# A change to a kernel

A Trainium2 kernel in Tile. Each change is traced through the code before it is run; then its result is given, and at the end why.

## The inputs

From the reference program:

~~~python
D_MODEL = 1024
BATCH = 1
SEQ = 512
DEPTH = 1
MIX_WIDTH = D_MODEL
NSA_WIDTH = MIX_WIDTH // 2
NSA_HEAD_DIM = 64
NSA_HEADS = NSA_WIDTH // NSA_HEAD_DIM
NSA_KV_HEADS = 2
NSA_GROUP = NSA_HEADS // NSA_KV_HEADS
NSA_KV_WIDTH = NSA_KV_HEADS * NSA_HEAD_DIM
CMP_STRIDE = 16
CMP_BLOCK = 2 * CMP_STRIDE
CMP_HIDDEN = 4 * NSA_HEAD_DIM
SEL_BLOCK = 64
N_SELECT = 16
WINDOW = 512
Q_BLOCK = 128
FORCED_SCORE = 1.0e4
MLSTM_WIDTH = MIX_WIDTH - NSA_WIDTH
MLSTM_HEADS = 4
MLSTM_V_DIM = MLSTM_WIDTH // MLSTM_HEADS
MLSTM_QK_DIM = MLSTM_V_DIM // 2
MLSTM_QK_WIDTH = MLSTM_HEADS * MLSTM_QK_DIM
MLSTM_CHUNK = 64
CONV_WIDTH = 4
REL_BUCKETS = 32
REL_MAX_DISTANCE = 128
MEM_TOKENS = 256
XATTN_HEADS = 4
XATTN_HEAD_DIM = D_MODEL // XATTN_HEADS
D_FF = -(-8 * D_MODEL // (3 * 256)) * 256
NORM_EPS = 1e-6
NEG_INF = -1.0e30
IN_WIDTH = sum(IN_SIZES)
IN_OFFSETS = tuple(int(o) for o in np.cumsum(IN_SIZES)[:-1])
DEPTH_2 = 2
N_A = DEPTH_2 // 2
N_B = DEPTH_2 - N_A
N_HEADS = 16
def setup_inputs(seed=0):
    out = dict(first_inputs(seed))
    for name, value in second_inputs(seed + 1).items():
        if name != "x":
            out[name + "_2"] = value
    return out
def setup_inputs(seed=0):
    import zlib
    import numpy as np
    out = dict(_drawn_inputs(seed))
    spreads = {}
    factors = {'cmp_pos_k': 8.0,
     'cmp_pos_v': 6.615,
     'conv_b': 5.522,
     'mlstm_norm': 3.57,
     'mix_norm_post': 3.404,
     'xattn_norm_pre': 4.263,
     'mem_norm': 2.747,
     'xattn_norm_post': 4.194,
     'ffn_norm_pre': 3.757,
     'ffn_norm_post': 5.925,
     'ffn1_norm_2': 8.0,
     'mix_norm_2': 8.0,
     'ffn2_norm_2': 8.0,
     'conv_b_pw1_2': 59.51,
     'conv_b_dw_2': 53.205,
     'conv_ln_g_2': 45.592,
     'conv_ln_b_2': 64.0,
     'conv_b_pw2_2': 61.584,
     'kv_norm_2': 26.468,
     'final_norm_2': 8.698}
    for name, (base, spread) in spreads.items():
        noise = np.random.default_rng([zlib.crc32(name.encode()), seed]).standard_normal(out[name].shape)
        drawn = base * np.exp(spread * noise) if base else spread * noise
        out[name] = __import__('jax').numpy.asarray(drawn.astype(out[name].dtype))
    for name, factor in factors.items():
        out[name] = (out[name] * factor).astype(out[name].dtype)
    return out
~~~

## The kernel

This version passes the check below. Parts that the changes do not touch are left out, as marked.

~~~python
import math
from contextlib import ExitStack
import numpy as np
import concourse.bass as bass
import concourse.tile as tile
from concourse import mybir
from concourse._compat import with_exitstack
F32 = mybir.dt.float32
F32R = mybir.dt.float32r
AF = mybir.ActivationFunctionType
ALU = mybir.AluOpType
P = 128
S = 512
D = 1024
KT = D // P
NT = S // P
DFF = 2816
FT = DFF // P
FH = FT // 2
MEM = 256
NEG = -1.0e30
FLOOR = 1.0e29
NSA_H = 8
BUCKETS = 32
CMP_N = 31
BW = 640
WB = (3, 4)
LAG = 3
XORDER = "Q0 Q1 Q2 P3 Q3 P4 S0 P5 S1 V0 Q4 Q5 P6 S2 V1 Q6 P7 Q7 S3 V2 V3"
WHOLE = slice(0, S)
HALVES = (slice(0, S // 2), slice(S // 2, S))
VECS = [
    ("mix_norm_pre", 8), ("mix_norm_post", 8), ("xattn_norm_pre", 8), ("mem_norm", 8),
    ("xattn_norm_post", 8), ("ffn_norm_pre", 8), ("ffn_norm_post", 8),
    ("ffn1_norm_0", 8), ("ffn1_norm_1", 8), ("mix_norm_0", 8), ("mix_norm_1", 8),
# ... lines 36 to 44 left out
VW = _o
@with_exitstack
def kernel_body(ctx: ExitStack, tc: tile.TileContext, t: dict, out: bass.AP, stop=None):
    nc = tc.nc
    const = ctx.enter_context(tc.tile_pool(name="const", bufs=1))
    act_p = ctx.enter_context(tc.tile_pool(name="act_p", bufs=1))
    wp = ctx.enter_context(tc.tile_pool(name="wp", bufs=3))
    dramp = ctx.enter_context(tc.tile_pool(name="dramp", bufs=1, space=bass.MemoryType.DRAM))
    uid = [0]
    def nm(s):
        uid[0] += 1
        return f"{s}_{uid[0]}"
    psum = ctx.enter_context(tc.tile_pool(name="psum", bufs=1, space=bass.MemoryType.PSUM))
    banks = {"mm": 2, "sc": 3, "tr": 2, "po": 1}
    turn = {"mm": ["mm", "tr", "mm", "tr", "po"], "at": ["sc"]}
    def ps_tile(tag):
        return psum.tile([P, 512], F32, tag=tag, bufs=banks[tag], name=nm(tag))
    def next_tile(kind):
        turn[kind].append(turn[kind].pop(0))
        return ps_tile(turn[kind][-1])
    def mm_tile():
        return next_tile("mm")
    def at_tile():
        return next_tile("at")
    def f32(ap):
        return ap.bitcast(F32)
    nhalf = const.tile([P, 4], F32, name="nhalf")
    nc.gpsimd.memset(nhalf, -0.5)
    nc.scalar.activation(const.tile([P, 4], F32, name="warm0"), nhalf, AF.Copy)
    vec = const.tile([P, VW], F32, name="vec")
    nc.scalar.dma_start(vec, t["vecs"])
    def load_x():
        xa = act_p.tile([P, KT, S], F32, name=nm("x"), tag="x")
        return xa, [xa[:, j] for j in range(KT)]
# ... lines 79 to 81 left out
    for j in range(KT):
        nc.sync.dma_start(x[j], t["xT"][j * P : (j + 1) * P, :])
        if j == KT - 2:
            w_next.append(wp.tile([P, D], F32, tag="wraw", bufs=WB[0], name="w_next"))
            nc.sync.dma_start(w_next[0], t["w_in_f"][1])
        if j == 0:
            w_first = wp.tile([P, D], F32, tag="wraw", bufs=WB[0], name="w_first")
# ... lines 89 to 91 left out
    ident = const.tile([P, P], F32, name="ident")
    nc.sync.dma_start(ident, t["ident"])
    tri = const.tile([P, P], F32, name="tri")
    nc.sync.dma_start(tri, t["tri"])
    t_strict = const.tile([P, P], F32, name="t_strict")
    nc.sync.dma_start(t_strict, t["tri_strict"])
    ones = const.tile([P, P], F32, name="ones")
    nc.vector.memset(ones, 1.0)
    def v(name, j):
        o = VOFF[name] + j
        return vec[:, o : o + 1]
# ... lines 103 to 116 left out
    def load_w(ap, width, raw=None, pieces=1, hp=1):
        if raw is None:
            raw = wp.tile([P, width], F32, tag="wraw", bufs=WB[0], name=nm("wraw"))
            nc.sync.dma_start(raw, ap)
        hi = wp.tile([P, width], F32R, tag="whi", bufs=WB[1], name=nm("whi"))
        lo = wp.tile([P, width], F32R, tag="wlo", bufs=WB[1], name=nm("wlo"))
        split(raw, hi, lo, pieces=pieces, hp=hp)
        return hi, lo
    def mm3(ps, lh, ll, rh, rl, start, stop):
        nc.tensor.matmul(ps, lh, rh, start=start, stop=False)
        nc.tensor.matmul(ps, lh, rl, start=False, stop=False)
        nc.tensor.matmul(ps, ll, rh, start=False, stop=stop)
    chain = []
    pe_order = ExitStack()
    def tick():
        if chain:
            chain[0][0] -= 1
            if chain[0][0] == 0:
                chain.pop(0)[1]()
    def order_pe():
        pe_order.enter_context(tc.manual_schedule(engines={mybir.EngineType.PE}))
    def free_pe():
        while chain:
            chain.pop(0)[1]()
        pe_order.close()
    def proj(ps, w, xs, ts=WHOLE):
        projs([(ps, w)], xs, ts)
    def projs(sets, xs, ts):
        for k in range(KT):
            sl = slice(k * P, (k + 1) * P)
            for ps, (hi, lo) in sets:
                mm3(ps[:, ts], hi[:, sl], lo[:, sl], xs[k][0][:, ts], xs[k][1][:, ts], k == 0, k == KT - 1)
                tick()
    def square_acc(src, j, state, ts=WHOLE, apart=False, eng=nc.gpsimd):
        if j == KT - 1 and apart:
            if "last" not in state:
                state["last"] = act_p.tile([P, S], F32, tag="sqlast", name=nm("sqlast"))
            nc.scalar.activation(state["last"][:, ts], src[:, ts], AF.Square)
            return
        sq = act_p.tile([P, S], F32, tag="sq", bufs=2, name=nm("sq"))
        nc.scalar.activation(sq[:, ts], src[:, ts], AF.Square)
        if j == 0:
            state["first"] = sq
        elif j == 1:
            state["acc"] = act_p.tile([P, S], F32, tag="sqacc", name=nm("sqacc"))
            eng.tensor_tensor(state["acc"][:, ts], state["first"][:, ts], sq[:, ts], ALU.add)
        else:
            eng.tensor_tensor(state["acc"][:, ts], state["acc"][:, ts], sq[:, ts], ALU.add)
    def inv_rms(state, eps=1e-6, ts=WHOLE, psum_only=False):
        if not state:
            for j in range(KT):
                square_acc(x[j], j, state, eng=nc.vector)
        sums = rms_sums(state, eps, ts)
        rt, pb = rms_rows(sums, ts)
        if psum_only:
            return rt, pb
        rb = act_p.tile([P, S], F32, tag="rb", bufs=2, name=nm("rb"))[:, : ts.stop - ts.start]
        nc.vector.tensor_copy(rb, pb)
        return rt, rb
    def rms_sums(state, eps, ts):
        n = (ts.stop - ts.start) // P
        pr = at_tile()
        accs = [state[k] for k in ("acc", "last") if k in state]
        for a, acc in enumerate(accs):
            for i in range(n):
                c = ts.start + i * P
                nc.tensor.matmul(pr[:, 4 * a + i : 4 * a + i + 1], acc[:, c : c + P], ones[:, 0:1], start=True, stop=True)
        ms = act_p.tile([P, 4], F32, tag="ms", bufs=2, name=nm("ms"))
        nc.vector.tensor_scalar(ms[:, :n], pr[:, :n], 1.0 / D, eps, ALU.mult, ALU.add)
        if len(accs) == 2:
            nc.vector.scalar_tensor_tensor(ms[:, :n], pr[:, 4 : 4 + n], 1.0 / D, ms[:, :n], ALU.mult, ALU.add)
        rt = act_p.tile([P, 4], F32, tag="rt", bufs=3, name=nm("rt"))
        nc.gpsimd.tensor_tensor(rt[:, :n], ms[:, :n], nhalf[:, :n], ALU.pow)
        return rt
    def rms_rows(rt, ts):
        n = (ts.stop - ts.start) // P
        pb = at_tile()
        for i in range(n):
            nc.tensor.transpose(pb[:, i * P : (i + 1) * P], rt[:, i : i + 1].to_broadcast([P, P]), ident)
        return rt, pb[:, : n * P]
    def split_x(j, gname):
        h = act_p.tile([P, S], F32R, tag=f"xh{j}", name=nm(f"xh{j}"))
        lo = act_p.tile([P, S], F32R, tag=f"xl{j}", name=nm(f"xl{j}"))
        split(x[j], h, lo, v(gname, j))
        return h, lo
    def post_norm_add(y, state, nxt):
        st2, xs = {}, []
        for j in range(KT):
            xs.append([act_p.tile([P, S], F32R, tag=f"x{q}{j}", name=nm(f"x{q}{j}")) for q in "hl"])
        def step(ts):
            sums = []
            def finish():
                _, rb = rms_rows(sums[0], ts)
                with tc.manual_schedule(engines={mybir.EngineType.DVE}):
                    for i in range(KT + LAG):
                        if i < KT:
                            nc.vector.tensor_tensor(y[i][:, ts], y[i][:, ts], rb, ALU.mult)
                            nc.gpsimd.tensor_tensor(x[i][:, ts], x[i][:, ts], y[i][:, ts], ALU.add)
                        if i >= LAG:
                            j = i - LAG
                            split(x[j][:, ts], xs[j][0][:, ts], xs[j][1][:, ts], v(nxt, j))
            chain.append([5, lambda: sums.append(rms_sums(state, 1e-6, ts))])
            chain.append([5, finish])
        return xs, st2, step
    def ffn(fp, xs, st, wg, wu, wd, out_cb, head=0, tail=0, step=None):
        r = []
        def up(p, pg, pu):
            if not r:
                r.append(inv_rms(st)[1])
            rb = r[0]
            gr = fp.tile([P, S], F32, tag="gr", bufs=2, name=nm("gr"))
            nc.vector.tensor_tensor(gr, pg, rb, ALU.mult)
            nc.scalar.activation(gr, gr, AF.Silu)
            su = fp.tile([P, S], F32, tag="su", bufs=2, name=nm("su"))
            nc.vector.tensor_tensor(su, pu, rb, ALU.mult)
            nc.vector.tensor_tensor(su, su, gr, ALU.mult)
            hh = fp.tile([P, S], F32R, tag=f"hh{p}", name=nm("hh"))
            hl = fp.tile([P, S], F32R, tag=f"hl{p}", name=nm("hl"))
            split(su, hh, hl)
            return hh, hl
        def down(half, n, ws, pd, h, ts=WHOLE):
            for k in range(FH):
                hi, lo = ws[k // 6]
                sl = slice(k % 6 * P, (k % 6 + 1) * P)
                mm3(pd[:, ts], hi[:, sl], lo[:, sl], h[k][0][:, ts], h[k][1][:, ts], k == 0, k == FH - 1)
                tick()
        for half in range(2):
            h = []
            nh = 0 if half else head
            ws = [[load_w(w[n], D, pieces=4) for w in (wg, wu)] for n in range(nh)]
            pss = [(mm_tile(), at_tile()) for n in range(nh)]
            for ts in HALVES:
                for n in range(nh):
                    projs(list(zip(pss[n], ws[n])), xs, ts)
            free_pe()
            for p in range(FH):
                n = half * FH + p
                if p < nh:
                    pg, pu = pss[p]
                else:
                    g = load_w(wg[n], D)
                    u = load_w(wu[n], D)
                    pg = mm_tile()
                    proj(pg, g, xs)
                    pu = at_tile()
                    proj(pu, u, xs)
                h.append(up(p, pg, pu))
            def load_down(n):
                return [load_w(wd[half, n][:, a * P : b * P], (b - a) * P) for a, b in ((0, 6), (6, FH))]
            nt = tail if half else 0
            for n in range(KT - nt):
                pd = mm_tile() if n % 2 else at_tile()
                down(half, n, load_down(n), pd, h)
                out_cb(half, n, pd, WHOLE)
            ws = {n: load_down(n) for n in range(KT - nt, KT)}
            pds = {n: mm_tile() if n % 2 else at_tile() for n in ws}
            if nt:
                order_pe()
            for ts in HALVES:
                for n in ws:
                    down(half, n, ws[n], pds[n], h, ts)
                    out_cb(half, n, pds[n], ts)
                if nt and step:
                    step(ts)
    def linear_out(xs, w, cb, tail=0, step=None):
        for n in range(KT - tail):
            wt = load_w(w[n], D)
            ps = mm_tile() if n % 2 else at_tile()
            proj(ps, wt, xs)
            cb(n, ps, WHOLE)
        ws = {n: load_w(w[n], D) for n in range(KT - tail, KT)}
        pss = {n: mm_tile() if n % 2 else at_tile() for n in ws}
        if tail:
            order_pe()
        for ts in HALVES:
            for n in ws:
                proj(pss[n], ws[n], xs, ts)
                cb(n, pss[n], ts)
            if step:
                step(ts)
    def dump():
        for j in range(KT):
            nc.sync.dma_start(out[j * P : (j + 1) * P, :], x[j])
    def open_pool(name, side, **kw):
        st_ = ExitStack()
        return st_, st_.enter_context(tc.tile_pool(name=name, bufs=1, side=side, **kw))
    raw0 = []
    xs, st = [], {}
    for j in range(KT):
        xs.append(split_x(j, "mix_norm_pre"))
        if j == 0:
            raw0.append(load_w(None, D, w_first, 2, 2))
    yn_s, yn = open_pool("yn", "left")
    ml_s, mp = open_pool("ml", "left")
    na_s, na = open_pool("na", "right")
    cmp_s, cq = open_pool("cq", "right")
    def feat(i):
        w = raw0.pop() if raw0 else load_w(t["w_in_f"][i], D, w_next.pop() if w_next else None, 2, 2)
        ps = mm_tile()
        proj(ps, w, xs)
        return ps
    cmpx = {}
    first = [feat(0), feat(1)]
    wide = load_w(t["w_in_f"][2], D)
    with tc.issue_after(last_hi[0].ins):
        for j in range(KT):
            square_acc(x[j], j, st, apart=True, eng=nc.vector)
    bq = cq
    relb = bq.tile([BUCKETS + 1, NSA_H], F32, name="relb")
    nc.vector.memset(relb[BUCKETS : BUCKETS + 1, :], NEG)
    nc.sync.dma_start(relb[0:BUCKETS, :], t["rel_bias_T"])
    onehot = bq.tile([P, 1024], F32, tag="Xh", name="onehot")[0 : BUCKETS + 1, 0:BW]
    nc.sync.dma_start(onehot, t["onehot"])
    flip = bq.tile([P, 2, 64], F32, tag="hidT", name="flip").rearrange("p a b -> p (a b)")
    nc.sync.dma_start(flip, t["flip"])
    urow = bq.tile([P, 1024], F32, tag="Xl", name="urow")[0:NSA_H, 0:BW]
    for c in range(2):
        pb = at_tile()
        sl = slice(c * 320, (c + 1) * 320)
        nc.tensor.matmul(pb[:NSA_H, :320], relb, onehot[:, sl], start=True, stop=True)
        nc.scalar.activation(urow[:, sl], pb[:NSA_H, :320], AF.Copy)
    uscr = dramp.tile([NSA_H, BW], F32, name="uscr")
    nc.scalar.dma_start(uscr, urow)
    got = []
    order_pe()
    chain.append([3, lambda: got.append(rms_sums(st, 1e-6, WHOLE))])
    chain.append([5, lambda: got.append(rms_rows(got[0], WHOLE)[1])])
    raw0.append(wide)
# ... lines 345 to 349 left out
    rb = act_p.tile([P, S], F32, tag="rb", bufs=2, name=nm("rb"))
    nc.vector.tensor_copy(rb, got[1])
    for ps, nme in zip(first, ("kc", "vc")):
        X = cq.tile([P, 2, 544], F32, name=f"X{nme}")
# ... lines 354 to 360 left out
    gsum = mp.tile([P, S], F32, name="gsum")
    nc.vector.tensor_tensor(gsum, ps, rb, ALU.mult)
    gsig = cq.tile([32, S], F32, name="gsig")
    nc.scalar.activation(gsig, gsum[0:32], AF.Sigmoid)
    _, T = load_x()
    def bias_tile(h):
        b = uscr[h : h + 1, 0:1]
        tf = mp.tile([P, 516], F32, tag=f"smo{h % 4}", name=nm("tf"))[:, :S]
        nc.scalar.dma_start(tf, bass.AP(tensor=b.tensor, offset=b.offset, ap=[[1, P], [1, S]]))
        pf = at_tile()
        nc.tensor.matmul(pf, flip, tf, start=True, stop=True)
        nc.scalar.activation(T[h], pf, AF.Copy, scale=-1.0)
    kz = {}
    for bi, br in enumerate(("slc", "win")):
        ps = feat(3 + bi) if bi else raw4
        for kv in range(2):
            z = na.tile([P, S], F32, name=f"kz_{br}{kv}")
# ... lines 378 to 382 left out
    kcz = na.tile([P, P], F32, name="kcz")
    nc.gpsimd.memset(kcz, 0.0)
    vbd = na.tile([P, P], F32, name="vbd")
    nc.gpsimd.memset(vbd, 0.0)
    w2 = cq.tile([P, 2, 2, P], F32, name="w2")
    nc.sync.dma_start(w2, t["cmp_w2"])
    def cmp_hidden(which, nme):
        X = cmpx[nme]
        Xp = cq.tile([P, 16, 2, 32], F32, tag="Xp", name=nm("Xp"))
# ... lines 392 to 397 left out
        Xh = cq.tile([P, 16, 64], F32R, tag="Xh", name=nm("Xh"))
        Xl = cq.tile([P, 16, 64], F32R, tag="Xl", name=nm("Xl"))
        split(Xp.rearrange("p a b c -> p a (b c)"), Xh, Xl)
        ph = at_tile()
        for c in range(4):
            hi, lo = load_w(t["cmp_w1"][which, c], 1024)
# ... lines 404 to 409 left out
    def cmp_out(which, ph):
        hid = cq.tile([64, 256], F32, tag="hid", name=nm("hid"))
        nc.scalar.activation(hid, ph[:64, :256], AF.Silu)
        pt = at_tile()
        for i in range(2):
            nc.tensor.transpose(pt[:, i * 64 : (i + 1) * 64], hid[:, i * P : (i + 1) * P], ident[0:64, 0:64])
        hidT = cq.tile([P, 2, 64], F32, tag="hidT", name=nm("hidT"))
        nc.vector.tensor_copy(hidT, pt[:, 0:128].rearrange("p (i c) -> p i c", i=2))
        pc = at_tile()
        if which == 0:
            for i in range(2):
# ... lines 421 to 431 left out
    for p in range(4):
        ps = feat(5 + p)
        q = na.tile([P, S], F32, name=f"qn{p}")
# ... lines 435 to 440 left out
    ig = act_p.tile([P, S], F32, tag="sq", bufs=2, name="ig")[0:4]
    fg = act_p.tile([P, S], F32, tag="sq", bufs=2, name="fg")[0:4]
# ... lines 443 to 445 left out
    ab = act_p.tile([P, S], F32, tag="sqacc", name="ab")[0:4]
# ... lines 447 to 450 left out
    Fc = act_p.tile([P, S], F32, tag="rb", bufs=2, name="Fc")[0:4]
    nc.vector.tensor_tensor_scan(Fc, ones[0:4, 0:1].to_broadcast([4, S]), fg, 0.0, ALU.mult, ALU.add)
    nc.vector.tensor_tensor(ig, ig, Fc, ALU.subtract)
    nM = act_p.tile([P, S], F32, tag="sqlast", name="nM")
# ... lines 455 to 457 left out
    nc.vector.tensor_tensor(fg, nM[0:4], Fc, ALU.subtract)
    pg = at_tile()
    for i in range(NT):
        nc.tensor.transpose(pg[:, i * 8 : i * 8 + 4], ig[:, i * P : (i + 1) * P], ident[0:4, 0:4])
        nc.tensor.transpose(pg[:, i * 8 + 4 : i * 8 + 8], fg[:, i * P : (i + 1) * P], ident[0:4, 0:4])
    Gt = mp.tile([P, NT, 4], F32, name="Gt")
    emt = mp.tile([P, NT, 4], F32, name="emt")
# ... lines 465 to 467 left out
    gtok = na.tile([P, NT, 24], F32, name="gtok")
    pg = at_tile()
    for i in range(NT):
        nc.tensor.transpose(pg[:, i * 32 : i * 32 + 24], gsig[0:24, i * P : (i + 1) * P], ident[0:24, 0:24])
    nc.vector.tensor_copy(gtok, pg[:, 0:128].rearrange("p (i c) -> p i c", i=4)[:, :, 0:24])
    def token_tiles(chunks, wd, xs_, ntok, cb, ws=None):
        per = 1024 // wd
        ws = ws or [load_w(c, 1024) for c in chunks]
        for i in range(ntok):
            ps = mm_tile()
            ts_ = slice(i * P, (i + 1) * P)
            for k in range(KT):
                hi, lo = ws[k // per]
                sl = slice((k % per) * wd, (k % per + 1) * wd)
                mm3(ps[:, :wd], xs_[k][0][:, ts_], xs_[k][1][:, ts_], hi[:, sl], lo[:, sl], k == 0, k == KT - 1)
                tick()
            cb(i, ps[:, :wd])
    vnsa = na.tile([P, NT, 256], F32, name="vnsa")
# ... lines 486 to 489 left out
    nw_s, nw = open_pool("nw", "right")
    ymix = []
    turn["mm"] = ["mm"]
    Pc = [nw.tile([P, P], F32, name=f"Pc{i}") for i in range(NT)]
    for i in range(NT):
        nc.gpsimd.memset(Pc[i], 0.0)
    def coef(sums, h, br, floor):
        sc = nw.tile([P, NT], F32, tag="coef", bufs=4, name=nm("coef"))
        if floor:
            nc.vector.tensor_scalar(sums, sums, 1e-30, None, ALU.max)
        nc.vector.reciprocal(sc, sums)
        nc.vector.tensor_tensor(sc, sc, gtok[:, :, 3 * h + br], ALU.mult)
        return sc
    def softmax_rows(ps, bias, ptile, sm, masked):
        nmx = nw.tile([P, 1], F32, tag="nmx", bufs=8, name=nm("nmx"))
        nc.vector.tensor_tensor_reduce(masked, ps, bias, 1.0, FLOOR, ALU.add, ALU.min, nmx)
        nc.scalar.activation(ptile, masked, AF.Exp, bias=nmx, scale=-1.0, accum_out=sm)
    def nsa_cmp(p):
        heads = (p, 4 + p)
        cs_ = [nw.tile([P, NT], F32, tag=f"cs{hx}", bufs=2, name=nm("cs")) for hx in range(2)]
        for i in range(NT):
# ... lines 511 to 513 left out
            for hx, h in enumerate(heads):
                c0 = 415 - 128 * i
                msk = nw.tile([P, 32], F32, tag="cmsk", bufs=4, name=nm("cmsk"))
# ... lines 517 to 523 left out
    def nsa_cmp_out(p):
        po = ps_tile("po")
        ptc = ps_tile("tr")
        for i in range(NT):
            nc.tensor.transpose(ptc[:, i * P : (i + 1) * P], Pc[i], ident)
        PcT = nw.tile([P, S], F32, tag="PcT", name=nm("PcT"))
        nc.vector.tensor_copy(PcT, ptc)
        nc.tensor.matmul(po, vbd, PcT, start=True, stop=False)
        return po
    def nsa_scores(p, bi, hx):
        br, h = ("slc", "win")[bi], p + 4 * hx
        sums = nw.tile([P, NT], F32, tag="sums", bufs=4, name=nm("sums"))
        Ps = []
        for i in range(NT):
            L = (i + 1) * P
            sc = ps_tile("sc")
            nc.tensor.matmul(sc[:, :L], qn[p][:, i * P : (i + 1) * P], kz[br, hx][:, :L], start=True, stop=True)
            pt_ = nw.tile([P, L], F32, tag=f"P{i}", bufs=3, name=nm("P"))
# ... lines 542 to 547 left out
    def nsa_transpose(hx, Ps):
        pt = nw.tile([P, 1280], F32, tag=f"PT{hx}", name=nm("PT"))
# ... lines 550 to 563 left out
    def nsa_values(po, bi, PT):
        o = 0
        for j in range(NT):
            n = S - j * P
            for hx in range(2):
                c0 = bi * 128 + hx * 64
                nc.tensor.matmul(po[64 * hx : 64 * hx + 64, j * P :], vnsa[:, j, c0 : c0 + 64],
                                 PT[hx][:, o : o + n], start=False, stop=bi == 1 and j == NT - 1)
            o += n
    units = [(p, bi, hx) for p in range(4) for bi in range(2) for hx in range(2)]
    live, PT, po = {}, {}, None
    nsa_cmp(0)
    for u in range(len(units) + 1):
        if u < len(units):
            live[u] = nsa_scores(*units[u])
        if u:
# ... lines 580 to 583 left out
            if hx == 1:
                nsa_values(po, bi, PT)
                if bi == 1:
                    yh = yn.tile([P, S], F32R, name=f"ynh{p}")
                    yl = yn.tile([P, S], F32R, name=f"ynl{p}")
                    split(po, yh, yl)
                    ymix.append((yh, yl))
            elif bi == 1 and p < 3:
                nsa_cmp(p + 1)
    qkm = []
    for c in range(4):
        ps = feat(9 + c)
        u = mp.tile([P, 516], F32, tag="smo3", name=nm("cu"))[:, : 3 + S]
        nc.gpsimd.memset(u[:, 0:3], 0.0)
        nc.vector.tensor_tensor(u[:, 3:], ps, rb, ALU.mult)
        a = mp.tile([P, 516], F32, tag=f"smo{c % 2}", name=nm("ca"))[:, :S]
# ... lines 600 to 603 left out
        if c < 2:
            zs = []
            for hf in range(2):
                z = mp.tile([P, S], F32, name=f"qm{c}{hf}")
# ... lines 608 to 612 left out
        else:
            z = mp.tile([P, S], F32, name=f"km{c}")
            nc.scalar.activation(z, a, AF.Silu, bias=v("conv_b", c))
            qkm.append(z)
    vml = mp.tile([P, NT, 4, 130], F32, name="vml")
    nc.gpsimd.memset(vml[:, :, :, 128:130], 1.0)
    for g in range(2):
        token_tiles([t["w_in_mv"][g, c] for c in range(2)], 256, xs, NT,
                    lambda i, ps, g=g: nc.scalar.activation(
                        vml[:, i, 2 * g : 2 * g + 2, 0:128], ps.rearrange("p (h d) -> p h d", h=2), AF.Copy,
                        scale=rt[:, i : i + 1]))
    smo = []
    for h in range(4):
        ps = feat(13 + h)
        z = mp.tile([P, 516], F32, tag=f"smo{h}", name=nm("smo"))[:, :S]
        nc.vector.tensor_tensor(z, ps, rb, ALU.mult)
        smo.append(z)
    nw_s.close()
    na_s.close()
    kv_s, kvm = open_pool("kvm", "right")
    kmem = [kvm.tile([P, MEM], F32, name=f"kmem{n}") for n in range(KT)]
    vmem = [kvm.tile([P, D], F32, name=f"vmem{i}") for i in range(2)]
    mm_s, mq = open_pool("mq", "right")
    mst, ms_ = {}, []
    for c in range(2):
        mraw = wp.tile([P, 4, MEM], F32, tag="wraw", bufs=WB[0], name=nm("memT"))
        nc.sync.dma_start(mraw, t["memT"][c].rearrange("p (k s) -> p k s", k=4))
        for k in range(4):
            j = 4 * c + k
            if j % 2 == 0:
                h2 = act_p.tile([P, 2, MEM], F32R, tag=f"xh{j // 2}", name=nm("memh"))
                l2 = act_p.tile([P, 2, MEM], F32R, tag=f"xl{j // 2}", name=nm("meml"))
            h, lo = h2[:, j % 2], l2[:, j % 2]
            split(mraw[:, k], h, lo, v("mem_norm", j))
            square_acc(mraw[:, k], j, mst, slice(0, MEM))
            ms_.append((h, lo))
    mrt, mrb = inv_rms(mst, ts=slice(0, MEM))
    lp_s, lp = open_pool("lp", "left")
    selh = lp.tile([P, 4, P], F32, name="selh")
    nc.gpsimd.memset(selh, 0.0)
    nc.scalar.dma_start(selh[0:4], t["selh"])
    for hp in range(2):
        As = {}
        for h in (2 * hp, 2 * hp + 1):
            pb = ps_tile("tr")
            nc.tensor.matmul(pb, selh[:, h], nM, start=True, stop=True)
            Mb = lp.tile([P, NT, P], F32, tag="Mb", name=nm("Mb"))
            pbv = pb.rearrange("p (i c) -> p i c", i=4)
            nc.vector.tensor_tensor(Mb, pbv, tri.unsqueeze(1).to_broadcast([P, NT, P]), ALU.add)
            for j in range(NT):
                n = S - j * P
                sc = ps_tile("sc")
                nc.tensor.matmul(sc[:, :n], qkm[2 + hp][:, j * P : (j + 1) * P], qkm[hp][h % 2][:, j * P :],
                                 start=True, stop=True)
                W = lp.tile([P, n], F32, tag=f"Wm{h % 2}{j}", name=nm("Wm"))
                nc.scalar.activation(W[:, 0:P], Mb[:, j], AF.Exp, bias=Gt[:, j, h : h + 1])
                if n > P:
                    nc.scalar.activation(W[:, P:], pb[:, (j + 1) * P :], AF.Exp, bias=Gt[:, j, h : h + 1])
                nc.vector.scalar_tensor_tensor(W, sc[:, :n], 0.125, W, ALU.mult, ALU.mult)
                As[h, j] = W
        yt = lp.tile([P, NT, 2, P], F32, tag="yt", name=nm("yt"))
        for i in range(NT):
            pn = ps_tile("sc").rearrange("p (h d) -> p h d", h=2)
            for hx in range(2):
                h = 2 * hp + hx
                for j in range(i + 1):
                    nc.tensor.matmul(pn[:, hx, 0:130], As[h, j][:, (i - j) * P : (i - j + 1) * P], vml[:, j, h],
                                     start=j == 0, stop=j == i)
            dn = lp.tile([P, 2], F32, tag="dn", bufs=4, name=nm("dn"))
            sq_ = lp.tile([P, 2], F32, tag="sqs", bufs=4, name=nm("sqs"))
            nsq = lp.tile([P, P], F32, tag="nsq", bufs=2, name=nm("nsq"))
            nc.scalar.activation(dn, pn[:, :, 128], AF.Abs)
            for hx in range(2):
                nc.scalar.activation(nsq, pn[:, hx, 0:P], AF.Square, accum_out=sq_[:, hx : hx + 1])
            nc.vector.tensor_tensor(dn, dn, emt[:, i, 2 * hp : 2 * hp + 2], ALU.max)
            nc.vector.scalar_tensor_tensor(dn, dn, 1e-6, dn, ALU.mult, ALU.mult)
            nc.vector.scalar_tensor_tensor(dn, sq_, 1.0 / 128, dn, ALU.mult, ALU.add)
            nc.gpsimd.tensor_tensor(dn, dn, nhalf[:, 0:2], ALU.pow)
            for hx in range(2):
                nc.vector.tensor_scalar(yt[:, i, hx], pn[:, hx, 0:P], dn[:, hx : hx + 1], None, ALU.mult)
        for hx in range(2):
            h = 2 * hp + hx
            nc.scalar.activation(smo[h], smo[h], AF.Sigmoid)
            tr = ps_tile("tr")
            for i in range(NT):
                nc.tensor.transpose(tr[:, i * P : (i + 1) * P], yt[:, i, hx], ident)
            nc.vector.tensor_tensor(smo[h], smo[h], tr, ALU.mult)
            yh = act_p.tile([P, S], F32R, tag=f"xh{4 + h}", name=nm("yh"))
            yl = act_p.tile([P, S], F32R, tag=f"xl{4 + h}", name=nm("yl"))
            split(smo[h], yh, yl, v("mlstm_norm", h))
            ymix.append((yh, yl))
    lp_s.close()
    ml_s.close()
    def mem_keys(n):
        w = load_w(t["w_xk"][n], D)
        ps = mm_tile()
        proj(ps, w, ms_, slice(0, MEM))
        nc.vector.tensor_tensor(kmem[n], ps[:, :MEM], mrb, ALU.mult)
    def mem_values(g, ws=None):
        token_tiles([t["w_xv"][g, c] for c in range(2)], 256, ms_, 2,
                    lambda i, ps: nc.scalar.activation(vmem[i][:, g * 256 : (g + 1) * 256], ps, AF.Copy,
                                                       scale=mrt[:, i : i + 1]), ws)
    for n in range(KT):
        mem_keys(n)
    for g in range(2):
        mem_values(g)
    xa, x = load_x()
    for j in range(KT):
        nc.sync.dma_start(x[j], t["xT"][j * P : (j + 1) * P, :])
    yp_s, yp = open_pool("yp", "left")
    y = [yp.tile([P, S], F32, name=f"y{j}") for j in range(KT)]
    yst = {}
    def y_cb(gname):
        def cb(n, ps, ts):
            square_acc(ps, n, yst, ts, True)
            nc.scalar.activation(y[n][:, ts], ps[:, ts], AF.Copy, scale=v(gname, n))
        return cb
    xs, st, norm = None, None, None
    def mix_step(ts):
        nonlocal xs, st, norm
        if norm is None:
            xs, st, norm = post_norm_add(y, yst, "xattn_norm_pre")
        norm(ts)
        mem_values(2 if ts == HALVES[0] else 3)
    linear_out(ymix, t["w_out"], y_cb("mix_norm_post"), 2, mix_step)
    yp_s.close()
    yn_s.close()
    mm_s.close()
    turn.update(mm=["mm", "tr"], at=["sc", "sc", "sc", "po"])
    if stop == "mix":
        dump()
        kv_s.close()
        return
    xp_s, xp = open_pool("xp", "left")
    qp_s, qp = open_pool("qp", "right")
    oh = []
    def x_proj(n):
        if n < head:
            ps = pss[n]
        else:
            wt = load_w(t["w_xq"][n], D)
            ps = mm_tile() if n % 2 else at_tile()
            proj(ps, wt, xs)
        return ps
    def x_query(n, ps):
        d = n % 2
        qf = qp.tile([P, S], F32, tag="qf", bufs=2, name=nm("qf"))
        nc.vector.scalar_tensor_tensor(qf, ps, 1.0 / 16.0, rb, ALU.mult, ALU.mult)
        h = qp.tile([P, S], F32R, tag=f"qxh{d}", bufs=2, name=nm("qxh"))
        lo = qp.tile([P, S], F32R, tag=f"qxl{d}", bufs=2, name=nm("qxl"))
        split(qf, h, lo)
        qx[n] = (h, lo)
    def x_scores(hd):
        km2, prs = [], []
        for d in range(2):
            h = qp.tile([P, MEM], F32R, tag=f"kh{d}", bufs=2, name=nm("kh"))
            lo = qp.tile([P, MEM], F32R, tag=f"kl{d}", bufs=2, name=nm("kl"))
            split(kmem[2 * hd + d], h, lo)
            km2.append((h, lo))
        for i in range(NT):
            sc = mm_tile()
            for d in range(2):
                q_, k_ = qx[2 * hd + d], km2[d]
                sl = slice(i * P, (i + 1) * P)
                mm3(sc[:, :MEM], q_[0][:, sl], q_[1][:, sl], k_[0], k_[1], d == 0, d == 1)
            st_ = qp.tile([P, 4], F32, tag="xst", bufs=8, name=nm("xst"))
            nc.vector.tensor_reduce(st_[:, 0:1], sc[:, :MEM], mybir.AxisListType.X, ALU.max, negate=True)
            pr = qp.tile([P, MEM], F32, tag="xpr", bufs=8, name=nm("xpr"))
            nc.scalar.activation(pr, sc[:, :MEM], AF.Exp, bias=st_[:, 0:1], accum_out=st_[:, 1:2])
            nc.vector.reciprocal(st_[:, 2:3], st_[:, 1:2])
            nc.gpsimd.tensor_scalar(pr, pr, st_[:, 2:3], 1.0, ALU.mult, ALU.mult)
            prs.append(pr)
        return prs
    def x_values(hd, prs):
        vs_ = []
        for m in range(2):
            h = qp.tile([P, 256], F32R, tag=f"vh{m}", name=nm("vh"))
            lo = qp.tile([P, 256], F32R, tag=f"vl{m}", name=nm("vl"))
            split(vmem[m][:, hd * 256 : hd * 256 + 256], h, lo)
            vs_.append((h, lo))
        pT = []
        for m in range(2):
            tr = at_tile()
            for i in range(NT):
                nc.tensor.transpose(tr[:, i * P : (i + 1) * P], prs[i][:, m * P : (m + 1) * P], ident)
            h = qp.tile([P, S], F32R, tag=f"pTh{m}", name=nm("pTh"))
            lo = qp.tile([P, S], F32R, tag=f"pTl{m}", name=nm("pTl"))
            split(tr, h, lo)
            pT.append((h, lo))
        for d in range(2):
            f = 2 * hd + d
            ps = mm_tile()
            for m in range(2):
                vh, vl = vs_[m]
                mm3(ps, vh[:, d * P : d * P + P], vl[:, d * P : d * P + P], pT[m][0], pT[m][1], m == 0, m == 1)
            h = xp.tile([P, S], F32R, name=f"oh{f}")
            lo = xp.tile([P, S], F32R, name=f"ol{f}")
            split(ps, h, lo)
            oh.append((h, lo))
    qx = {}
    head = 3
    ws = [load_w(t["w_xq"][n], D, pieces=4) for n in range(head)]
    pss = [mm_tile() if n % 2 else at_tile() for n in range(head)]
    for ts in HALVES:
        projs(list(zip(pss, ws)), xs, ts)
    free_pe()
    _, rb = inv_rms(st)
    prs = {}
    for step in XORDER.split():
        k, n = step[0], int(step[1:])
        if k == "P":
            pss[n:] = [x_proj(n)]
        elif k == "Q":
            x_query(n, pss[n])
        elif k == "S":
            prs[n] = x_scores(n)
        else:
            x_values(n, prs[n])
    qp_s.close()
    yp_s, yp = open_pool("yp2", "right")
    y = [yp.tile([P, S], F32, name=f"yx{j}") for j in range(KT)]
    yst = {}
    xs, st, step = post_norm_add(y, yst, "ffn_norm_pre")
    linear_out(oh, t["w_xo"], y_cb("xattn_norm_post"), 3, step)
    xp_s.close()
    yp_s.close()
    kv_s.close()
    if stop == "xattn":
        dump()
        return
    fs = ExitStack()
    fp = fs.enter_context(tc.tile_pool(name="fp", bufs=1))
    y = [fp.tile([P, S], F32, name=f"yf{j}") for j in range(KT)]
    yst = {}
    def ff_cb(half, n, ps, ts):
        if half == 0:
            nc.scalar.activation(y[n], ps, AF.Copy)
        else:
            nc.vector.tensor_tensor(y[n][:, ts], y[n][:, ts], ps[:, ts], ALU.add)
            square_acc(y[n], n, yst, ts, True)
            nc.scalar.activation(y[n][:, ts], y[n][:, ts], AF.Copy, scale=v("ffn_norm_post", n))
    xs2, st2, step = post_norm_add(y, yst, "ffn1_norm_0")
    ffn(fp, xs, st, t["wg0"], t["wu0"], t["wd0"], ff_cb, 2, 2, step)
    xs, st = xs2, st2
    fs.close()
    if stop == "ffn":
        dump()
        return
    last_add = [None]
    def half_ffn(xs, st, idx, nxt, head=0, tail=0, step=None, ap=False):
        st2, xs2 = {}, []
        def cb(half, n, ps, ts):
            last_add[0] = nc.vector.scalar_tensor_tensor(x[n][:, ts], ps[:, ts], 0.5, x[n][:, ts], ALU.mult, ALU.add)
            if half == 1:
                if nxt is not None:
                    xs2.append(split_x(n, nxt))
                square_acc(x[n], n, st2, ts, ap)
        with tc.tile_pool(name=f"fp{idx}", bufs=1) as fp:
            ffn(fp, xs, st, t[f"wg{idx}"], t[f"wu{idx}"], t[f"wd{idx}"], cb, head, tail,
                step and (lambda ts: step(st2, ts)))
        return xs2, st2
    xs, st = half_ffn(xs, st, 1, "mix_norm_0", head=2)
    if stop == "f1":
        dump()
        return
    rt, rb = inv_rms(st)
    cs = ExitStack()
    cp = cs.enter_context(tc.tile_pool(name="cp", bufs=1))
    conv = []
    macc = cp.tile([P, S], F32, name="macc")
    lst = {}
    dmask = cp.tile([P, 32], F32, name="dmask")
    nc.scalar.dma_start(dmask, t["dmask"])
    wtap = cp.tile([P, KT * 32], F32, name="wtap")
    nc.scalar.dma_start(wtap, t["w_tap"])
    G = 5
    def gate(j, pg, pa, gl, ts):
        gt = cp.tile([P, S], F32, tag="gt", bufs=2, name=nm("gt"))[:, ts]
        nc.vector.tensor_tensor(gt, pg[:, ts], rb[:, ts], ALU.mult)
        nc.scalar.activation(gt, gt, AF.Sigmoid, bias=v("b_pw1", KT + j))
        g = gl[:, 30 + ts.start : 30 + ts.stop]
        nc.vector.tensor_tensor(g, pa[:, ts], rb[:, ts], ALU.mult)
        nc.vector.scalar_tensor_tensor(g, g, v("b_pw1", j), gt, ALU.add, ALU.mult)
    def replicate(gl, R, ts):
        c0 = ts.start + 4 * G - 4 if ts.start else 0
        w = ts.stop + 4 * G - 4 - c0
        scr = dramp.tile([P, S + 4 * G], F32, tag="glscr", bufs=2, name=nm("glscr"))
        nc.sync.dma_start(scr[:, : w + 4], gl[:, c0 : c0 + w + 4])
        for r in range(4):
            a = scr[0:1, r : r + 1]
            nc.sync.dma_start(R[32 * r : 32 * r + 32, :, c0 : c0 + w],
                              bass.AP(tensor=a.tensor, offset=a.offset, ap=[[S + 4 * G, 32], [32 * (S + 4 * G), 4], [1, w]]))
    def glu_tiles(j):
        sets = [(at_tile(), load_w(t["w_pw1"][KT + j], D)), (mm_tile(), load_w(t["w_pw1"][j], D))]
        gl = cp.tile([P, 544], F32, tag="gl", bufs=3, name=nm("gl"))
        nc.gpsimd.memset(gl[:, 0:30], 0.0)
        R = cp.tile([P, 4, S + 4 * G - 4], F32, tag="R", bufs=2, name=nm("R"))
        wbd = cp.tile([P, 4 * G, 32], F32, tag="wbd", bufs=2, name=nm("wbd"))
        nc.gpsimd.tensor_tensor(wbd, dmask.unsqueeze(1).to_broadcast([P, 4 * G, 32]),
                                wtap[:, 32 * j : 32 * j + 4 * G].unsqueeze(2).to_broadcast([P, 4 * G, 32]), ALU.mult)
        conv.append(cp.tile([P, S], F32, name=f"conv{j}"))
        return sets, gl, R, wbd
    def glu(j, sets, gl, R, wbd, ts=WHOLE):
        if ts == WHOLE:
            for ps, w in sets:
                proj(ps, w, xs)
        else:
            projs(sets, xs, ts)
        gate(j, sets[0][0], sets[1][0], gl, ts)
        replicate(gl, R, ts)
    def depthwise(j, sets, gl, R, wbd, ts=WHOLE):
        pc = at_tile()
        for g in range(G):
            for cg in range(4):
# ... lines 927 to 930 left out
        c2 = cp.tile([P, S], F32, tag="c2", bufs=2, name=nm("c2"))[:, ts]
# ... lines 932 to 945 left out
    def ln_sums(ts):
        n = (ts.stop - ts.start) // P
        pr = at_tile()
        for last in range(2):
            for q, accs in enumerate(((macc, conv[-1]), (lst["acc"], lst["last"]))):
# ... lines 951 to 954 left out
        lm = cp.tile([P, 8], F32, tag="lm", bufs=2, name=nm("lm"))[:, : 2 * n]
        nc.vector.tensor_scalar(lm, pr[:, 0 : 2 * n], 1.0 / D, None, ALU.mult)
        nc.vector.scalar_tensor_tensor(lm, pr[:, 2 * n : 4 * n], 1.0 / D, lm, ALU.mult, ALU.add)
        m2 = cp.tile([P, 4], F32, tag="m2", bufs=2, name=nm("m2"))[:, :n]
# ... lines 959 to 961 left out
    def ln_mean(n, lm, m2, ts):
        pmu = at_tile()
        for i in range(n):
            nc.tensor.transpose(pmu[:, i * P : (i + 1) * P], lm[:, i : i + 1].to_broadcast([P, P]), ident)
        mu = cp.tile([P, S], F32, tag="mu", name=nm("mu"))[:, : n * P]
# ... lines 967 to 975 left out
    def ln_finish(n, lm, m2, ts):
        pb = at_tile()
        for i in range(n):
            nc.tensor.transpose(pb[:, i * P : (i + 1) * P], m2[:, i : i + 1].to_broadcast([P, P]), ident)
        for j in range(KT):
            c = conv[j][:, ts]
            last = nc.vector.tensor_tensor(c, c, pb[:, : n * P], ALU.mult)
            nc.scalar.activation(c, c, AF.Silu, bias=v("ln_b", j), scale=v("ln_g", j))
            split(c, ys[j][0][:, ts], ys[j][1][:, ts])
        return last
# ... lines 986 to 994 left out
    tl = glu_tiles(j)
    glu(j, *tl, ts=HALVES[0])
    depthwise(j - 1, *pend)
    ws = [load_w(t["w_pw2"][n], D, pieces=2) for n in range(2)]
    glu(j, *tl, ts=HALVES[1])
    nc.scalar.activation(cp.tile([P, 1], F32, name="warm"), ident[:, 0:1], AF.Silu)
    depthwise(j, *tl, ts=HALVES[0])
    ys = [[act_p.tile([P, S], F32R, tag=f"x{q}{j}", name=nm(f"c{q}{j}")) for q in "hl"] for j in range(KT)]
    sums = ln_sums(HALVES[0])
    ln_mean(*sums, HALVES[0])
    last = ln_finish(*sums, HALVES[0])
    depthwise(j, *tl, ts=HALVES[1])
    st2, xs2 = {}, []
    def pw2_cb(n, ps, ts):
        nc.vector.scalar_tensor_tensor(x[n], ps, v("b_pw2", n), x[n], ALU.add, ALU.add)
        xs2.append(split_x(n, "ffn2_norm_0"))
        square_acc(x[n], n, st2)
    with tc.issue_after(last.ins):
        ws += [load_w(t["w_pw2"][n], D, pieces=4) for n in (2, 3)]
    pss = [mm_tile() if n % 2 else at_tile() for n in range(4)]
    sums = []
    chain.append([8, lambda: sums.extend(ln_sums(HALVES[1]))])
    chain.append([5, lambda: ln_mean(*sums, HALVES[1])])
    chain.append([6, lambda: ln_finish(*sums, HALVES[1])])
    sets = list(zip(pss, ws))
    for ts in HALVES:
        projs(sets[:2], ys, ts)
        projs(sets[2:], ys, ts)
    free_pe()
    for n in range(KT):
        if n < 4:
            ps = pss[n]
        else:
            wt = load_w(t["w_pw2"][n], D)
            ps = mm_tile() if n % 2 else at_tile()
            proj(ps, wt, ys)
        pw2_cb(n, ps, WHOLE)
# ... lines 1032 to 1040 left out
    kp = kvs.enter_context(tc.tile_pool(name="kp", bufs=1))
    rt, rb = inv_rms(st)
    ksh = []
    for n in range(KT):
        w = load_w(t["w_k"][n], D)
        ps = mm_tile()
        proj(ps, w, xs)
        k_ = kp.tile([P, S], F32, tag=f"ksh{n}", name=f"ksh{n}")
        nc.vector.tensor_tensor(k_, ps, rb, ALU.mult)
        ksh.append(k_)
    vsh = kp.tile([P, NT, D], F32, name="vsh")
# ... lines 1052 to 1063 left out
    sp = ss.enter_context(tc.tile_pool(name="sp", bufs=1))
    at_out = []
    def stick_proj(ps, w, half):
        hi, lo = w
        for k in range(4 * half, 4 * half + 4):
            sl = slice(k * P, (k + 1) * P)
            mm3(ps, hi[:, sl], lo[:, sl], xs[k][0], xs[k][1], k == 0, k == KT - 1)
    def stick_scores(n, hx, ps):
        qz = sp.tile([P, S], F32, tag=f"qz{hx}", bufs=2, name=nm("qz"))
# ... lines 1073 to 1076 left out
        for i in range(NT):
            L = (i + 1) * P
            sc = mm_tile()
            nc.tensor.matmul(sc[:, :L], qz[:, i * P : (i + 1) * P], ksh[n][:, :L], start=True, stop=True)
            be = sp.tile([P, L], F32, tag=f"be{i}", bufs=2, name=nm("be"))
            ob = sp.tile([P, S + 1], F32, tag="ob", bufs=3, name=nm("ob"))
            rm = sp.tile([P, S], F32, tag="rm", bufs=3, name=nm("rm"))
            dg = sp.tile([P, P], F32, tag="dg", bufs=3, name=nm("dg"))
# ... lines 1085 to 1097 left out
    def stick_transpose(hx, Ws):
        pt = sp.tile([P, 1280], F32, tag=f"PT{hx}", bufs=1, name=nm("PT"))
        o = 0
        for js in ((0,), (1,), (2, 3)):
            tr = at_tile()
            c = 0
            for j in js:
# ... lines 1105 to 1113 left out
    def stick_values(n, PTs):
        po = at_tile()
        o = 0
        for j in range(NT):
# ... lines 1118 to 1123 left out
        h = kp.tile([P, S], F32R, tag=f"ksh{n}", name=f"sh{n}")
        lo = sp.tile([P, S], F32R, name=f"sl{n}")
        split(po, h, lo)
        at_out.append((h, lo))
    w = load_w(t["w_q"][0], D)
    qps = mm_tile()
    for half in range(2):
        stick_proj(qps, w, half)
    Wl, PTs = None, []
    for u in range(2 * KT + 1):
# ... lines 1134 to 1137 left out
        if n + 1 < KT:
            if hx == 0:
                w = load_w(t["w_q"][n + 1], D)
                qps = mm_tile()
            stick_proj(qps, w, hx)
        if u:
# ... lines 1144 to 1149 left out
    def wo_cb(n, ps, ts):
        nc.vector.tensor_tensor(x[n], x[n], ps, ALU.add)
        xs2.append(split_x(n, "ffn2_norm_1"))
        square_acc(x[n], n, st2)
    linear_out(at_out, t["w_o"], wo_cb)
    ss.close()
    kvs.close()
# ... lines 1157 to 1160 left out
    def final(st, ts):
        if ts == HALVES[0]:
            sums = []
            chain.append([5, lambda: sums.append(rms_sums(st, 1e-6, ts))])
            chain.append([5, lambda: rows.append(rms_rows(sums[0], ts)[1])])
            return
        rows.append(inv_rms(st, ts=ts, psum_only=True)[1])
        with tc.issue_after(last_add[0].ins):
            for ts, rb in zip(HALVES, rows):
                rs = act_p.tile([P, S], F32, tag="rb", bufs=2, name=nm("rs"))
# ... lines 1171 to 1182 left out
def _tile_cols(w):
    K, N = w.shape
    return np.ascontiguousarray(w.reshape(K // P, P, N // P, P).transpose(2, 1, 0, 3)).reshape(N // P, P, K)
def _tile_rows(w, per):
    K, N = w.shape
    return np.ascontiguousarray(w.reshape(K // (P * per), per, P, N).transpose(0, 2, 1, 3)).reshape(-1, P, per * N)
def _quarters(w):
    return np.stack([_tile_rows(w[:, g : g + 256], 4) for g in range(0, w.shape[1], 256)])
def _tile_down(w):
    a = w.reshape(2, FH, P, KT, P).transpose(0, 3, 2, 1, 4)
    return np.ascontiguousarray(a).reshape(2, KT, P, FH * P)
def _bucket(d):
    n = np.maximum(d, 0)
    nf = np.maximum(n, 1).astype(np.float32)
    big = 16 + (np.log(nf / np.float32(16)) / np.float32(math.log(8.0)) * np.float32(16)).astype(np.int32)
    return np.where(n < 16, n, np.minimum(big, BUCKETS - 1))
def _layout(i):
# ... lines 1200 to 1231 left out
    d["w_in_mv"] = _quarters(mv)
    wo = i["w_out"][0]
    d["w_out"] = _tile_cols(np.concatenate([wo[:512][pair], wo[512:]], axis=0))
    d["cmp_w1"] = np.stack([_tile_rows(i["cmp_w1_k"][0], 4), _tile_rows(i["cmp_w1_v"][0], 4)])
    w2 = np.stack([np.concatenate([i[n][0], i[n][0]], axis=1) for n in ("cmp_w2_k", "cmp_w2_v")])
# ... lines 1237 to 1255 left out
    def col(a):
        return a.reshape(-1, P).T
    gbias = np.zeros((P, 2), f)
    gbias[32:36, 0], gbias[64:68, 1] = i["mlstm_gate_bias"][0][0], i["mlstm_gate_bias"][0][1]
    vs = {
        "mix_norm_pre": col(i["mix_norm_pre"][0]), "mix_norm_post": col(i["mix_norm_post"][0]),
        "xattn_norm_pre": col(i["xattn_norm_pre"][0]), "mem_norm": col(i["mem_norm"][0]),
        "xattn_norm_post": col(i["xattn_norm_post"][0]), "ffn_norm_pre": col(i["ffn_norm_pre"][0]),
# ... lines 1264 to 1278 left out
def kernel(**inputs):
    import concourse.bacc as _bacc
    from concourse.bass_utils import run_bass_kernel_spmd as _run
    arrays = _layout({k: np.asarray(a) for k, a in inputs.items()})
    nc = _bacc.Bacc("TRN2", target_bir_lowering=False, num_devices=1)
    t = {k: nc.dram_tensor(k, a.shape, mybir.dt.from_np(a.dtype), kind="ExternalInput").ap() for k, a in arrays.items()}
    out = nc.dram_tensor("outT", (D, S), F32, kind="ExternalOutput").ap()
    with tile.TileContext(nc, schedule_with_timeline_sim=True) as tc:
        kernel_body(tc, t, out)
    r = _run(nc, [arrays], core_ids=[0])
    return np.ascontiguousarray(np.asarray(r.results[0]["outT"]).T)[None]
~~~

## The check

Each version is built for the chip and then run in the instruction-level simulator with its race detector on. The run must end, and the outputs must be finite and agree with the reference within bounds. A version can fail by a data race, a semaphore race, a deadlock, NaN or inf, wrong values, a read of memory that it has not written, or a refusal by the build. The simulator fills memory that was never written with NaN and refuses most reads of bytes that still belong to an earlier tile. Tile gives a tile its slot at its first write; tiles of one tag take their slots in the order in which the code first writes them, while other ready work may be reordered; a deadlock over slots is found when the kernel is built.

## Change 1, to the kernel above

~~~diff
--- before.py
+++ after.py
@@ -714,7 +714,7 @@
                                                        scale=mrt[:, i : i + 1]), ws)
     for n in range(KT):
         mem_keys(n)
-    for g in range(2):
+    for g in range(4):
         mem_values(g)
     xa, x = load_x()
     for j in range(KT):
@@ -733,8 +733,7 @@
         if norm is None:
             xs, st, norm = post_norm_add(y, yst, "xattn_norm_pre")
         norm(ts)
-        mem_values(2 if ts == HALVES[0] else 3)
-    linear_out(ymix, t["w_out"], y_cb("mix_norm_post"), 2, mix_step)
+    linear_out(ymix, t["w_out"], y_cb("mix_norm_post"), 5, mix_step)
     yp_s.close()
     yn_s.close()
     mm_s.close()
~~~

### Trace

1. Hunk 1: `for g in range(2)` becomes `range(4)`, so `mem_values` runs for g = 0..3 right after `mem_keys`. It touches `vmem` columns, tags `wraw`/`whi`/`wlo`, and `mm` banks. Hunk 2a: `mem_values(2 if ts == HALVES[0] else 3)` leaves `mix_step`. Hunk 2b: the `tail` argument of `linear_out` for `w_out` goes from 2 to 5, touching `ws`, `pss` and the order of PE work.

2. Are all columns of `vmem` still written, and in bounds? `vmem[i][:, g * 256 : (g + 1) * 256]` gives 0:256, 256:512, 512:768 and 768:1024 for g = 0..3, in a tile of width D = 1024. Each is written once for i = 0, 1, before `x_values` reads them. `g` is a parameter of `mem_values`, so the lambda takes the right value. Closed by that slice.

3. Are the operands of the moved calls ready? `ms_`, `mrt` and the `vmem` tiles are set before the loop, and g = 0, 1 already use them there. `xh0..xh3`, which hold `ms_`, are rewritten only in `finish` of `post_norm_add`, which comes later in the code. The move makes those reads earlier, so no stale read arises from hunk 1.

4. Does the chain still drain without the ticks of `mem_values`? After `norm(HALVES[0])` the chain holds counts 5 and 5. The second half now brings 5 × 8 = 40 ticks, so both entries fire there. After `norm(HALVES[1])` the two entries wait for ticks of the `w_xq` `projs`, or for `free_pe()`, which pops the rest. With 8 × 3 ticks in the first half of `w_xq`, they fire at ticks 5 and 10, ahead of the second-half reads of `xs`. Closed.

5. Which slots does the tail hold? `ws = {n: load_w(w[n], D) for n in range(KT - tail, KT)}` now covers n = 3, 4, 5, 6, 7: five pairs. `load_w` takes `whi` and `wlo` with `bufs=WB[1]`, and `WB = (3, 4)` gives four slots each. The raw tiles are dead once split, so three slots of `wraw` suffice.

6. Can the fifth pair be written? First writes go in code order: n = 3, 4, 5, 6 take the four slots once the loads of n = 0..2 are released. The split for n = 7 needs the slot of n = 3, released after its last reader. That reader is `proj(pss[n], ws[n], xs, ts)` with n = 3 and `ts = HALVES[1]`.

7. Could the PE run that second-half projection before the first-half one of n = 7? `if tail: order_pe()` enters `manual_schedule` with `EngineType.PE` ahead of the loops, fixing code order on the PE. The order is half 0: 3, 4, 5, 6, 7; then half 1: 3, 4, 5, 6, 7. Half 0 of n = 7 reads `ws[7]`, which waits for half 1 of n = 3, which stands behind it. That is a cycle. With the earlier tail of 2 (n = 6, 7) two pairs sat in four slots, so nothing was held up.

8. Do the PSUM banks tell the same story? At this point `turn["mm"] = ["mm"]` holds from the NSA part; `turn.update(...)` comes only after `linear_out`. `pss` takes `mm_tile()` for odd n: 3, 5, 7, three tiles on `"mm": 2`. `at_tile()` serves 4 and 6 from the three `sc` banks, leaving one for `rms_sums` and `rms_rows`. `pss[7]` has its first write in half 0 and needs the bank of `pss[3]`, whose last readers are the `cb` for n = 3, half 1: `square_acc(ps, ...)` and the `AF.Copy` activation. Those need the half 1 matmuls of n = 3, again behind half 0 of n = 7. A second, independent cycle.

9. Could the halves damage each other inside a bank? Half 1 begins with `start=True`, which the Trainium skill's PSUM page says clears written bits of the bank, not data; half 0 is complete by then. No fault there, and it comes after the stall anyway.

10. Forecast: the move of `mem_values` is harmless, but tail 5 wants five `whi`/`wlo` pairs from four slots and three `mm` tiles from two banks, all alive across both halves with the PE in fixed order. Both cycles hold on every schedule, and are expected to be found when slots are assigned in the build, before any value is computed. The failure forecast is a deadlock.

Verdict before the run: it deadlocks (chance of passing: 2 in 100).

### Result

The version deadlocked.

~~~text
DeadlockException: Deadlock detected!
Tile kh_945_4615 (needed by I-4617, InstActivation from kernel.py::109) is waiting for a slot of tag 'kh0' of pool 'qp' (bufs=2); all of that tag's slots are held by kh_887_4373, kh_907_4464.
Tile kh_947_4619 (needed by I-4621, InstActivation from kernel.py::109) is waiting for a slot of tag 'kh1' of pool 'qp' (bufs=2); all of that tag's slots are held by kh_889_4377, kh_909_4468.
Tile vh_961_4675 (needed by I-4677, InstActivation from kernel.py::109) is waiting for a slot of tag 'vh0' of pool 'qp' (bufs=1); all of that tag's slots are held by vh_923_4524.
Tile vh_963_4679 (needed by I-4681, InstActivation from kernel.py::109) is waiting for a slot of tag 'vh1' of pool 'qp' (bufs=1); all of that tag's slots are held by vh_925_4528.
Tile whi_801_3663 (needed by I-3665, InstActivation from kernel.py::109) is waiting for a slot of tag 'whi' of pool 'wp' (bufs=4); all of that tag's slots are held by whi_789_3639, whi_792_3645, whi_795_3651, whi_798_3657.
Tile wraw_843_4042 (needed by I-4043, InstDMACopy from kernel.py::120) is waiting for a slot of tag 'wraw' of pool 'wp' (bufs=3); all of that tag's slots are held by wraw_800_3661, wraw_837_4024, wraw_840_4033.
If the tiles on a line above must be live at the same time, raise bufs= for their tag or give some of them another tag.
  line 1285, in kernel: with tile.TileContext(nc, schedule_with_timeline_sim=True) as tc:
~~~

## Trying a fix

Steps 5 to 7 found it: `whi_801_3663` is the pair of n = 7, and its four holders, `whi_789_3639` to `whi_798_3657`, are n = 3 to 6. Step 8 adds the third `mm` bank. A repair needs four pairs and two banks, hence tail 4.

~~~diff
--- before.py
+++ after.py
@@ -734,5 +734,5 @@
             xs, st, norm = post_norm_add(y, yst, "xattn_norm_pre")
         norm(ts)
-    linear_out(ymix, t["w_out"], y_cb("mix_norm_post"), 5, mix_step)
+    linear_out(ymix, t["w_out"], y_cb("mix_norm_post"), 4, mix_step)
     yp_s.close()
     yn_s.close()
~~~

With n = 4 to 7 the tail holds exactly four `whi`/`wlo` pairs, both `mm` banks and two of three `sc` banks, so `rms_sums` and `rms_rows` can share the third in turn. The moved `mem_values` stay. The remaining risk is that the second `finish` is now traced in the `w_xq` projections, after `yp_s.close()`; the `w_xo` stage already passes with that order. Chance of passing: 86 in 100.

The patched version deadlocked.

~~~text
DeadlockException: Deadlock detected!
Tile po_1133_5677 (needed by I-5678, InstMatmult from kernel.py::195) is waiting for a slot of tag 'po' of pool 'psum' (bufs=1); all of that tag's slots are held by po_1116_5402.
Tile mm_1173_5860 (needed by I-5861, InstMatmult from kernel.py::126) is waiting for a slot of tag 'mm' of pool 'psum' (bufs=2); all of that tag's slots are held by mm_1113_5399, mm_1149_5716.
Tile sc_1174_5885 (needed by I-5886, InstMatmult from kernel.py::126) is waiting for a slot of tag 'sc' of pool 'psum' (bufs=3); all of that tag's slots are held by sc_1114_5400, sc_1150_5741, sc_1162_5813.
Tile tr_1185_5932 (needed by I-5933, InstMatmult from kernel.py::126) is waiting for a slot of tag 'tr' of pool 'psum' (bufs=2); all of that tag's slots are held by tr_1115_5401, tr_1161_5788.
[cut]
~~~

### A second try, on top of the first

The first fault is gone: no `whi` waits. Another, which it hid, now shows; the message is cut after `tr`. `mm_1113_5399`, `sc_1114_5400`, `tr_1115_5401`, `po_1116_5402` are the head of the first `ffn`. Without `mem_values(3)` the chain of `mix_step` fires after `turn.update`, and `rms_sums` and `rms_rows` draw two more `at` tiles. Before that head come 2 + 2 + 2 + 2 + 8 + 4 + 2 = 22 draws, 20 in the base. So `pu` takes `po_1116_5402`; three `sc` draws later `rms_rows` of `inv_rms` asks for `po_1133_5677`. `up` frees `pu` only with the `rb` made from that row: a cycle. The deleted call's ticks set it off. A repair must fire the chain before `turn.update`, without closing the PE order; that keeps the calls where the change put them.

~~~diff
--- before.py
+++ after.py
@@ -735,4 +735,6 @@
         norm(ts)
     linear_out(ymix, t["w_out"], y_cb("mix_norm_post"), 4, mix_step)
+    while chain:
+        chain.pop(0)[1]()
     yp_s.close()
     yn_s.close()
~~~

Both entries now draw from `at` = ["sc"], before the pools close, so every later draw matches the base and the head of `ffn` gets two `sc` tiles. The PE meets the rows right after the tail; they need the squares and sums of all eight tiles, n = 0 to 7, whose matmuls stand earlier. Tiles n = 4 and 6 leave a third `sc` bank. A fault in the cut text or in the earlier `xh4` to `xh7` rewrites is the remaining risk. Chance of passing: 88 in 100.

The patched version passed the check.

The run passes, so both deadlocks are cured in the simulator; the patched version was not run on a chip. No run tested tail 4 with the drain removed from a mended `ffn` head. "A repair must fire the chain before `turn.update`" is too strong: drawing the tiles of the `ffn` head from another list could also break that cycle. Nor does a run show that the PE order has to stay open. "Hence tail 4" names the largest tail that fits; tails 2 and 3 stay within the same slots. "No `whi` waits" goes beyond the message, which is cut; that the first fault is gone follows from the `ffn` tiles that its printed lines name as held, since their matmuls come after the tail. Given up are the fifth tail tile and the place of the second norm rows among the `w_xq` projections.

## Why change 1 failed

The rule comes from the code and the message's own advice: weight pairs and PSUM tiles live across both halves under a fixed PE order may not exceed their tag's slots. Tail 2 protected these lines.

The second fault has its own rule. A tile drawn from a rotating list takes its tag from the number of draws before it. A tile that stays live until a norm row is ready must not hold the only bank that the row will draw. In the kernel before the change, the ticks of `mem_values(3)` fired the chain ahead of `turn.update`, so 20 draws preceded the `ffn` head and both of its `at` tiles came from `sc`. The patched version restores that count by emptying the chain before the update.

On a chip. The build stops while the instructions are being ordered, so no program exists and nothing reaches a chip.

The trace in hindsight. The forecast of a deadlock was right. Steps 5 to 7 decided it: five pairs, `WB = (3, 4)`, and a PE order that puts half 0 of n = 7 before half 1 of n = 3. The printed holders of `whi` bear out that count.

The second cycle of step 8 also stands in the code, but the printed lines of the message name no PSUM tile, and no run tested that cycle alone.

Step 4 closed its question too soon, and step 10 called the move of `mem_values` harmless. The chain does drain, but after `turn.update`, where its two draws shift the `at` rotation; the first try's run shows the result. The patched version retains `range(4)` and the shortened `mix_step`, which settles steps 2 and 3 as far as the simulator goes.

To carry over. When a tail that is processed in two halves under a fixed PE order is lengthened, count the weight pairs and PSUM tiles that stay live across both halves against `bufs` of each tag. When calls that tick a deferred chain are moved, check also on which side of a change to the tile rotation the chain then fires.
